# A change to a kernel

A Trainium2 kernel in Tile for eight cores. Each change is traced through the code before it is run; then its result is given, and at the end why.

## The inputs

From the reference program:

~~~python
D_MODEL = 1024
BATCH = 1
SEQ = 256
DEPTH = 1
HEAD_DIM = 64
MOBA_HEADS = D_MODEL // 128
MOBA_WIDTH = MOBA_HEADS * HEAD_DIM
DIFF_HEADS = D_MODEL // 256
DIFF_QK_WIDTH = DIFF_HEADS * 2 * HEAD_DIM
DIFF_VDIM = 2 * HEAD_DIM
DIFF_WIDTH = DIFF_HEADS * DIFF_VDIM
MIX_WIDTH = MOBA_WIDTH + DIFF_WIDTH
IN_WIDTH = 4 * MOBA_WIDTH + 2 * DIFF_QK_WIDTH + 2 * DIFF_WIDTH
MOBA_BLOCK = 256
MOBA_TOPK = 3
MOBA_QCHUNK = 32
DIFF_QBLOCK = 128
NORM_EPS = 1e-6
NEG_INF = -1e30
kernel_name = "hymba_moba_diffattn_alibi_block"
_drawn_inputs = setup_float32
def setup_float32(seed: int = 0) -> dict:
    key = jax.random.key(0)
    ks = jax.random.split(key, 13)
    f32 = jnp.float32
    nrm = lambda k, shape: jax.random.normal(k, shape, dtype=f32)
    return {
        "x": nrm(ks[0], (BATCH, SEQ, D_MODEL)),
        "norm_g": 1.0 + 0.02 * nrm(ks[1], (DEPTH, D_MODEL)),
        "w_in": nrm(ks[2], (DEPTH, D_MODEL, IN_WIDTH)) * D_MODEL ** -0.5,
        "moba_q_norm": 1.0 + 0.02 * nrm(ks[3], (DEPTH, HEAD_DIM)),
        "moba_k_norm": 1.0 + 0.02 * nrm(ks[4], (DEPTH, HEAD_DIM)),
        "diff_q_norm": 1.0 + 0.02 * nrm(ks[5], (DEPTH, HEAD_DIM)),
        "diff_k_norm": 1.0 + 0.02 * nrm(ks[6], (DEPTH, HEAD_DIM)),
        "lambda_q1": 0.1 * nrm(ks[7], (DEPTH, HEAD_DIM)),
        "lambda_k1": 0.1 * nrm(ks[8], (DEPTH, HEAD_DIM)),
        "lambda_q2": 0.1 * nrm(ks[9], (DEPTH, HEAD_DIM)),
        "lambda_k2": 0.1 * nrm(ks[10], (DEPTH, HEAD_DIM)),
        "diff_subln": 1.0 + 0.02 * nrm(ks[11], (DEPTH, DIFF_VDIM)),
        "w_out": nrm(ks[12], (DEPTH, MIX_WIDTH, D_MODEL)) * MIX_WIDTH ** -0.5,
    }
def setup_float32(seed=0):
    import zlib
    import numpy as np
    out = dict(_drawn_inputs(seed))
    spreads = {}
    factors = {'norm_g': 4.009,
     'moba_q_norm': 8.0,
     'moba_k_norm': 8.0,
     'diff_q_norm': 8.0,
     'diff_k_norm': 8.0,
     'lambda_q1': 25.992,
     'lambda_k1': 40.624,
     'lambda_q2': 21.78,
     'lambda_k2': 32.977,
     'diff_subln': 24.467}
    for name, (base, spread) in spreads.items():
        noise = np.random.default_rng([zlib.crc32(name.encode()), seed]).standard_normal(out[name].shape)
        drawn = base * np.exp(spread * noise) if base else spread * noise
        out[name] = __import__('jax').numpy.asarray(drawn.astype(out[name].dtype))
    for name, factor in factors.items():
        out[name] = (out[name] * factor).astype(out[name].dtype)
    return out
def setup_inputs():
    return {k: jnp.asarray(v).astype(jnp.bfloat16) for k, v in setup_float32(0).items()}
~~~

## The kernel

This version passes the check below.

~~~python
import numpy as np
import concourse.bass as bass
from concourse import mybir
BF = mybir.dt.bfloat16
F16 = mybir.dt.float16
F32 = mybir.dt.float32
ALU = mybir.AluOpType
ACT = mybir.ActivationFunctionType
AX = mybir.AxisListType
ET = mybir.EngineType
GROUPS = [list(range(8))]
EPS = 1e-6
LAMBDA_INIT = 0.2
NEG = -1e30
def input_shard_spec():
    return {
        "w_in": (None, None, "core_a"),
        "w_out": (None, None, ("core_a", "core_b", "hbm")),
    }
def _core_table():
    rows = np.zeros((8, 128, 8), np.float32)
    for i in range(8):
        f, j = divmod(i, 4)
        if f == 0:
            s0, s1 = 2.0 ** -(2 * j + 1), 2.0 ** -(2 * j + 2)
        else:
            s0 = s1 = 2.0 ** (-2.0 * (j + 1))
        rows[i, :, 0] = f
        rows[i, :, 1] = 1 - f
        rows[i, :, 2] = s0
        rows[i, :, 3] = s1
        rows[i, :, 4] = f / 128.0
        rows[i, :, 5] = f * EPS + (1 - f)
    return rows
def kernel(tc, ins, outs):
    nc = tc.nc
    table = nc.inline_tensor(_core_table(), name="core_table")
    with (
        tc.sbuf_pool(name="sb", bufs=1) as sb,
        tc.psum_pool(name="ps", bufs=1) as ps,
        tc.manual_schedule(engines={ET.PE, ET.Activation, ET.DVE, ET.SP, ET.Pool}),
    ):
        _body(tc, nc, ins, outs, table, sb, ps)
def _body(tc, nc, ins, outs, table, sb, ps):
    x, w_in, w_out, out = ins["x"], ins["w_in"], ins["w_out"], outs[0]
    V, S, P, T = nc.vector, nc.scalar, nc.gpsimd, nc.tensor
    x_sb = sb.tile([128, 2, 1024], BF, name="x_sb")
    for t in range(2):
        nc.sync.dma_start(out=x_sb[:, t, :], in_=x[0, t * 128:(t + 1) * 128, :])
    S.preload_act_table_set("natural_log_exp_and_others")
    g8 = sb.tile([128, 8], BF, name="g8")
    S.dma_start(out=g8[:], in_=ins["norm_g"][0].rearrange("(p c) -> p c", c=8))
    pid_a = S.partition_id()
    j_a = S.snap(pid_a % 4)
    pid_s = nc.sync.partition_id()
    j_s = nc.sync.snap(pid_s % 4)
    wv = w_in[0].rearrange("(p c) (s j e) -> p c s j e", c=8, s=4, j=4)
    w_sb = sb.tile([128, 4, 8, 128], BF, name="w_sb")
    def load_w(eng, j, s, c0, c1):
        eng.dma_start(out=w_sb[:, s, c0:c1, :], in_=wv[:, c0:c1, s, bass.ds(j, 1), :].rearrange("p c o e -> p c (o e)"))
    load_w(S, j_a, 1, 0, 8)
    load_w(nc.sync, j_s, 0, 0, 4)
    load_w(nc.sync, j_s, 0, 4, 8)
    load_w(nc.sync, j_s, 3, 0, 8)
    load_w(nc.sync, j_s, 2, 0, 8)
    wo = sb.tile([128, 8, 128], BF, name="wo")
    nc.sync.dma_start(out=wo[:], in_=w_out[0].rearrange("(r p) e -> p r e", p=128))
    zero = sb.tile([128, 128], BF, name="zero")
    V.memset(zero[:], 0.0)
    blk = sb.tile([128, 128], BF, name="blk")
    V.memset(blk[:], 0.0)
    V.memset(blk[0:64, 0:64], 1.0)
    V.memset(blk[64:128, 64:128], 1.0)
    ones = sb.tile([128, 128], BF, name="ones")
    V.memset(ones[:], 1.0)
    row1 = sb.tile([1, 128], F32, name="row1")
    V.memset(row1[:], 1.0)
    cb = sb.tile([128, 2], F32, name="cb")
    V.memset(cb[:, 0:1], EPS)
    V.memset(cb[:, 1:2], 64.0 * EPS)
    pid_v = V.partition_id()
    ident = sb.tile([128, 128], F16, name="ident")
    P.memset(ident[:], 1.0)
    P.affine_select(out=ident[:], in_=ident[:], pattern=[[-1, 128]], compare_op=ALU.is_equal, fill=0.0, base=0, channel_multiplier=1)
    rows = sb.tile([5, 128], BF, name="rows")
    for r, nm_ in enumerate(("moba_q_norm", "moba_k_norm", "diff_q_norm", "diff_k_norm")):
        P.dma_start(out=rows[r:r + 1, :].rearrange("o (h d) -> o h d", h=2), in_=ins[nm_][:, :].unsqueeze(1).to_broadcast([1, 2, 64]))
    P.dma_start(out=rows[4:5, :], in_=ins["diff_subln"][:, :])
    pid_p = P.partition_id()
    ct = sb.tile([128, 8], F32, name="ct")
    P.dma_start(out=ct[:], in_=table[bass.ds(pid_p, 1), :, :].rearrange("o p k -> (o p) k"))
    lamv = sb.tile([1, 4, 64], BF, name="lamv")
    for r, nm_ in enumerate(("lambda_q1", "lambda_k1", "lambda_q2", "lambda_k2")):
        P.dma_start(out=lamv[:, r, :], in_=ins[nm_][:, :])
    dist = sb.tile([128, 256], F32, name="dist")
    P.iota(dist[:], pattern=[[1, 256]], base=-128, channel_multiplier=-1, allow_small_or_imprecise_dtypes=True)
    bias = sb.tile([128, 2, 256], BF, name="bias")
    for c in range(2):
        P.tensor_scalar(out=bias[:, c, :], in0=dist[:], scalar1=ct[:, 2 + c:3 + c], scalar2=1.0, op0=ALU.mult, op1=ALU.mult)
        P.affine_select(out=bias[:, c, 128:256], in_=bias[:, c, 128:256], pattern=[[-1, 128]],
                        compare_op=ALU.is_ge, fill=NEG, base=0, channel_multiplier=1)
    warm_ps = ps.tile([128, 128], F32, name="warm_ps", tag="W")
    def warm(n):
        for _ in range(n):
            T.matmul(warm_ps[:], zero[:], zero[:], start=True, stop=True)
    warm(34)
    sp = sb.tile([128, 2, 2], F32, name="sp")
    junk = sb.tile([128, 2, 1024], BF, name="junk")
    rstd = sb.tile([128, 2], F32, name="rstd")
    xn = sb.tile([128, 2, 1024], F16, name="xn")
    xT = sb.tile([128, 8, 256], F16, name="xT")
    xT_ps = [ps.tile([128, 8, 128], F16, name=f"xT_ps{t}", tag=f"T{t}") for t in range(2)]
    g8f = sb.tile([128, 8], F32, name="g8f")
    for t in range(2):
        S.activation(junk[:, t, 0:512], x_sb[:, t, 0:512], ACT.Square, accum_out=sp[:, t, 0:1])
        V.scalar_tensor_tensor(out=junk[:, t, 512:1024], in0=x_sb[:, t, 512:1024], scalar=1.0 / 1024.0, in1=x_sb[:, t, 512:1024],
                               op0=ALU.mult, op1=ALU.mult, accum_out=sp[:, t, 1:2])
        V.tensor_scalar(out=sp[:, t, 1:2], in0=sp[:, t, 1:2], scalar1=EPS, scalar2=None, op0=ALU.add)
        S.activation(rstd[:, t:t + 1], sp[:, t, 0:1], ACT.Ln, scale=1.0 / 1024.0, bias=sp[:, t, 1:2])
        S.activation(rstd[:, t:t + 1], rstd[:, t:t + 1], ACT.Exp, scale=-0.5)
    V.tensor_copy(g8f[:], g8[:])
    for t in range(2):
        V.tensor_scalar(out=xn[:, t, :], in0=x_sb[:, t, :], scalar1=rstd[:, t:t + 1], scalar2=None, op0=ALU.mult)
    for t in range(2):
        xnv = xn[:, t, :].rearrange("p (d c) -> p c d", c=8)
        sl = slice(t * 128, (t + 1) * 128)
        for c in (0, 1, 2, 5, 6, 3, 4, 7):
            T.transpose(xT_ps[t][:, c, :], xnv[:, c, :], ident[:])
        for a, b in ((0, 3), (3, 5)):
            V.tensor_tensor(out=xT[:, a:b, sl], in0=xT_ps[t][:, a:b, :], in1=g8f[:, a:b].unsqueeze(2).to_broadcast([128, b - a, 128]), op=ALU.mult)
        for c in (5, 6, 7):
            S.activation(xT[:, c, sl], xT_ps[t][:, c, :], ACT.Copy, scale=g8f[:, c:c + 1])
    ORDER = (0, 1, 2, 5, 6, 3, 4, 7)
    small_ps = ps.tile([128, 8], F32, name="small_ps", tag="V")
    T.matmul(small_ps[:, 0:5], rows[:, :], ident[0:5, 0:5], start=True, stop=True)
    cols = sb.tile([128, 5], F32, name="cols")
    V.tensor_copy(cols[:], small_ps[:, 0:5])
    gains = sb.tile([128, 4], F32, name="gains")
    gqk = sb.tile([128, 1], F32, name="gqk")
    hgain = sb.tile([128, 1], F32, name="hgain")
    V.tensor_tensor(out=gains[:, 0:1], in0=cols[:, 0:1], in1=cols[:, 1:2], op=ALU.mult)
    V.tensor_tensor(out=gains[:, 1:2], in0=cols[:, 2:3], in1=cols[:, 3:4], op=ALU.mult)
    V.tensor_tensor(out=gains[:, 0:1], in0=gains[:, 0:1], in1=ct[:, 1:2], op=ALU.mult)
    V.scalar_tensor_tensor(out=gqk[:], in0=gains[:, 1:2], scalar=ct[:, 0:1], in1=gains[:, 0:1], op0=ALU.mult, op1=ALU.add)
    V.tensor_scalar(out=gains[:, 2:3], in0=cols[:, 4:5], scalar1=ct[:, 0:1], scalar2=(1.0 - LAMBDA_INIT), op0=ALU.mult, op1=ALU.mult)
    V.tensor_tensor(out=hgain[:], in0=gains[:, 2:3], in1=ct[:, 1:2], op=ALU.add)
    ss_ps = [ps.tile([128, 256], F32, name=f"ss_ps{i}", tag=("SS", "T0")[i]) for i in range(2)]
    sq = sb.tile([128, 2, 256], BF, name="sq")
    rs = sb.tile([128, 2, 256], F32, name="rs")
    kT = sb.tile([128, 256], F16, name="kT")
    qT = sb.tile([128, 256], F16, name="qT")
    k_ps = ps.tile([128, 256], F32, name="k_ps", tag="K")
    q_ps = ps.tile([128, 256], F32, name="q_ps", tag="Q")
    g_ps = ps.tile([128, 256], F32, name="g_ps", tag="G")
    def proj(pt, s, cs):
        for c in cs:
            T.matmul(pt[:], w_sb[:, s, c, :], xT[:, c, :], start=(c == cs[0] and pt_first[s]), stop=(c == cs[-1] and pt_last[s]))
    pt_first, pt_last = {1: True, 0: True, 3: True}, {1: True, 0: False, 3: False}
    proj(k_ps, 1, ORDER)
    S.activation(sq[:, 0, :], k_ps[:], ACT.Square)
    proj(q_ps, 0, (0, 1, 2, 3))
    T.matmul(ss_ps[0][:], blk[:], sq[:, 0, :], start=True, stop=True)
    S.activation(rs[:, 0, :], ss_ps[0][:], ACT.Ln, scale=1.0 / 64.0, bias=cb[:, 0:1])
    S.activation(rs[:, 0, :], rs[:, 0, :], ACT.Exp, scale=-0.5)
    V.scalar_tensor_tensor(out=kT[:], in0=k_ps[:], scalar=gqk[:, 0:1], in1=rs[:, 0, :], op0=ALU.mult, op1=ALU.mult)
    pt_first[0], pt_last[0] = False, True
    proj(q_ps, 0, (4, 5, 6, 7))
    S.activation(sq[:, 1, :], q_ps[:], ACT.Square)
    proj(g_ps, 3, (0, 1, 2, 3))
    T.matmul(ss_ps[1][:], blk[:], sq[:, 1, :], start=True, stop=True)
    S.activation(rs[:, 1, :], ss_ps[1][:], ACT.Ln, scale=1.0, bias=cb[:, 1:2])
    S.activation(rs[:, 1, :], rs[:, 1, :], ACT.Exp, scale=-0.5)
    V.tensor_tensor(out=qT[:], in0=q_ps[:], in1=rs[:, 1, :], op=ALU.mult)
    s_ps, p_sb = {}, {}
    for t in (0, 1):
        kn = 128 * (t + 1)
        p_sb[t] = sb.tile([128, 2, 256], F16, name=f"p_sb{t}")
        for c in range(2):
            s_ps[t, c] = ps.tile([128, 256], F32, name=f"s{t}{c}", tag=("T1", "SS", "T0", "K")[2 * t + c])
    def score_bias(t, c):
        kn = 128 * (t + 1)
        T.matmul(s_ps[t, c][:, 0:kn], ident[:], bias[:, c, 256 - kn:256], start=True, stop=False)
    def score(t, c):
        kn = 128 * (t + 1)
        T.matmul(s_ps[t, c][:, 0:kn], qT[c * 64:(c + 1) * 64, t * 128:(t + 1) * 128], kT[c * 64:(c + 1) * 64, 0:kn], start=False, stop=True)
    score_bias(0, 0)
    score_bias(0, 1)
    pt_first[3], pt_last[3] = False, True
    proj(g_ps, 3, (4, 5, 6, 7))
    ga = sb.tile([128, 256], F32, name="ga")
    gs = sb.tile([128, 256], F32, name="gs")
    S.activation(ga[:], g_ps[:], ACT.Abs)
    S.activation(ga[:], ga[:], ACT.Exp, scale=-1.0)
    S.activation(ga[:], ga[:], ACT.Ln, bias=1.0)
    score_bias(1, 0)
    score_bias(1, 1)
    for t, c in ((0, 0), (0, 1), (1, 0), (1, 1)):
        score(t, c)
    lj = sb.tile([1, 2, 64], F32, name="lj")
    ld = sb.tile([1, 2], F32, name="ld")
    le = sb.tile([1, 2], F32, name="le")
    nl1 = sb.tile([1, 1], F32, name="nl1")
    lv = lamv[:].rearrange("p (h o) d -> p h o d", o=2)
    P.tensor_tensor(out=lj[:], in0=lv[:, :, 0, :], in1=lv[:, :, 1, :], op=ALU.mult)
    V.reduce_sum(ld[:], lj[:], axis=AX.X)
    S.activation(le[:], ld[:], ACT.Exp)
    P.tensor_scalar(out=nl1[:], in0=le[:, 1:2], scalar1=le[:, 0:1], scalar2=-LAMBDA_INIT, op0=ALU.subtract, op1=ALU.add)
    T.matmul(small_ps[:, 5:6], row1[:], nl1[:], start=True, stop=True)
    v_ps = ps.tile([128, 2, 128], F32, name="v_ps", tag="W")
    vs = sb.tile([128, 2, 2, 128], BF, name="vs")
    for t in range(2):
        for c in range(8):
            T.matmul(v_ps[:, t, :], xT[:, c, t * 128:(t + 1) * 128], w_sb[:, 2, c, :], start=(c == 0), stop=(c == 7))
    nm = sb.tile([128, 2, 2], F32, name="nm")
    rsum = sb.tile([128, 2, 2], F32, name="rsum")
    for t in (0, 1):
        kn = 128 * (t + 1)
        for c in range(2):
            V.tensor_reduce(out=nm[:, t, c:c + 1], in_=s_ps[t, c][:, 0:kn], axis=AX.X, op=ALU.max, negate=True)
            S.activation(p_sb[t][:, c, 0:kn], s_ps[t, c][:, 0:kn], ACT.Exp, bias=nm[:, t, c:c + 1], accum_out=rsum[:, t, c:c + 1])
    al = sb.tile([128, 4], F32, name="al")
    nlam = sb.tile([128, 1], F32, name="nlam")
    inv = sb.tile([128, 1], F32, name="inv")
    oeps = sb.tile([128, 1], F32, name="oeps")
    alt = sb.tile([128, 2, 2, 64], F32, name="alt")
    V.tensor_tensor(out=nlam[:], in0=small_ps[:, 5:6], in1=ct[:, 0:1], op=ALU.mult)
    V.tensor_scalar(out=inv[:], in0=nlam[:], scalar1=-1.0, scalar2=1.0, op0=ALU.mult, op1=ALU.max)
    V.tensor_tensor(out=inv[:], in0=inv[:], in1=nlam[:], op=ALU.max)
    V.reciprocal(inv[:], inv[:])
    P.tensor_copy(al[:, 0:1], inv[:])
    P.tensor_tensor(out=al[:, 1:2], in0=inv[:], in1=ct[:, 0:1], op=ALU.mult)
    P.tensor_tensor(out=al[:, 2:3], in0=nlam[:], in1=inv[:], op=ALU.mult)
    P.tensor_tensor(out=al[:, 3:4], in0=al[:, 2:3], in1=ct[:, 1:2], op=ALU.add)
    for i in range(4):
        P.tensor_copy(alt[:, i // 2, i % 2, :], al[:, i:i + 1].to_broadcast([128, 64]))
    P.tensor_tensor(out=oeps[:], in0=inv[:], in1=inv[:], op=ALU.mult)
    P.tensor_tensor(out=oeps[:], in0=oeps[:], in1=ct[:, 5:6], op=ALU.mult)
    pT_ps = [ps.tile([128, 2, 2, 128], F16, name=f"pT_ps{t}", tag=("Q", "V")[t]) for t in range(2)]
    pT = [sb.tile([128, 2, 2, 128], F16, name=f"pT{t}") for t in range(2)]
    def norm_transpose(t, c):
        kn = 128 * (t + 1)
        V.reciprocal(rsum[:, t, c:c + 1], rsum[:, t, c:c + 1])
        V.tensor_scalar(out=p_sb[t][:, c, 0:kn], in0=p_sb[t][:, c, 0:kn], scalar1=rsum[:, t, c:c + 1], scalar2=None, op0=ALU.mult)
        for kb in range(t + 1):
            T.transpose(pT_ps[t][:, c, kb, :], p_sb[t][:, c, kb * 128:(kb + 1) * 128], ident[:])
    norm_transpose(0, 0)
    norm_transpose(0, 1)
    V.tensor_copy(pT[0][:, :, 0, :], pT_ps[0][:, :, 0, :])
    norm_transpose(1, 0)
    norm_transpose(1, 1)
    for c in range(2):
        V.tensor_tensor(out=vs[:, c, :, :], in0=v_ps[:], in1=alt[:, c, :, :].rearrange("p h d -> p (h d)").unsqueeze(1).to_broadcast([128, 2, 128]), op=ALU.mult)
    S.copy(pT[1][:], pT_ps[1][:])
    V.scalar_tensor_tensor(out=ga[:], in0=g_ps[:], scalar=0.0, in1=ga[:], op0=ALU.min, op1=ALU.subtract)
    S.activation(ga[:], ga[:], ACT.Exp)
    V.tensor_tensor(out=gs[:], in0=g_ps[:], in1=ga[:], op=ALU.mult)
    every = [sb.tile([128, 8, 128], BF, name=f"every{t}") for t in range(2)]
    yall = [sb.tile([128, 8, 128], BF, name=f"yall{t}") for t in range(2)]
    osq = sb.tile([128, 2, 128], BF, name="osq")
    og = sb.tile([128, 2, 128], F32, name="og")
    ors = sb.tile([128, 2, 128], F32, name="ors")
    mixT = [sb.tile([128, 128], BF, name=f"mixT{t}") for t in range(2)]
    y = [sb.tile([128, 128], BF, name=f"y{t}") for t in range(2)]
    with tc.collective(replica_groups=GROUPS, shared_outs=[b[:] for b in every + yall], sems=4) as cc:
        for t in range(2):
            o_ps = ps.tile([128, 128], F32, name=f"o_ps{t}", tag=("T1", "T0")[t])
            n = 2 * (t + 1)
            for i in range(n):
                c, kb = i % 2, i // 2
                T.matmul(o_ps[:], vs[:, c, kb, :], pT[t][:, c, kb, :], start=(i == 0), stop=(i == n - 1))
            S.activation(osq[:, t, :], o_ps[:], ACT.Square)
            V.scalar_tensor_tensor(out=og[:, t, :], in0=o_ps[:], scalar=hgain[:, 0:1], in1=gs[:, t * 128:(t + 1) * 128], op0=ALU.mult, op1=ALU.mult)
            os_ps = ps.tile([128, 128], F32, name=f"os_ps{t}", tag=("SS", "K")[t])
            T.matmul(os_ps[:], ones[:], osq[:, t, :], start=True, stop=True)
            S.activation(ors[:, t, :], os_ps[:], ACT.Ln, scale=ct[:, 4:5], bias=oeps[:, 0:1])
            S.activation(ors[:, t, :], ors[:, t, :], ACT.Exp, scale=-0.5)
            V.tensor_tensor(out=mixT[t][:], in0=og[:, t, :], in1=ors[:, t, :], op=ALU.mult)
            inc = cc.remote_dma_broadcast_einops(every[t][:], mixT[t][:], remote_sem=cc.sems[t], repeat="R p f -> S p R f")
        for t in range(2):
            cc.wait_inc(cc.sems[t], inc, acquire=[every[t][:]])
            y_ps = ps.tile([128, 128], F32, name=f"y_ps{t}", tag=("Q", "V")[t])
            for r in range(8):
                T.matmul(y_ps[:], every[t][:, r, :], wo[:, r, :], start=(r == 0), stop=(r == 7))
            V.tensor_tensor(out=y[t][:], in0=y_ps[:], in1=x_sb[:, t, bass.ds(pid_v * 128, 128)], op=ALU.add)
            inc = cc.remote_dma_broadcast_einops(yall[t][:], y[t][:], remote_sem=cc.sems[2 + t], repeat="R p f -> S p R f")
        for t in range(2):
            cc.wait_inc(cc.sems[2 + t], inc, acquire=[yall[t][:]])
    for t in range(2):
        nc.sync.dma_start(out=out[0, t * 128:(t + 1) * 128, :], in_=yall[t][:].rearrange("p r e -> p (r e)"))
~~~

## The check

Each version is built for the chip and then run in the instruction-level simulator with its race detector on. The run must end, and the outputs must be finite and agree with the reference within bounds. A version can fail by a data race, a semaphore race, a deadlock, NaN or inf, wrong values, a read of memory that it has not written, or a refusal by the build. The simulator fills memory that was never written with NaN and refuses most reads of bytes that still belong to an earlier tile. Tile gives a tile its slot at its first write; tiles of one tag take their slots in the order in which the code first writes them, while other ready work may be reordered; a deadlock over slots is found when the kernel is built.

## Change 1, to the kernel above

~~~diff
--- before.py
+++ after.py
@@ -4,6 +4,7 @@
 BF = mybir.dt.bfloat16
 F16 = mybir.dt.float16
 F32 = mybir.dt.float32
+F32R = mybir.dt.float32r
 ALU = mybir.AluOpType
 ACT = mybir.ActivationFunctionType
 AX = mybir.AxisListType
@@ -44,25 +45,30 @@
 def _body(tc, nc, ins, outs, table, sb, ps):
     x, w_in, w_out, out = ins["x"], ins["w_in"], ins["w_out"], outs[0]
     V, S, P, T = nc.vector, nc.scalar, nc.gpsimd, nc.tensor
+    S.preload_act_table_set("natural_log_exp_and_others")
     x_sb = sb.tile([128, 2, 1024], BF, name="x_sb")
     for t in range(2):
         nc.sync.dma_start(out=x_sb[:, t, :], in_=x[0, t * 128:(t + 1) * 128, :])
-    S.preload_act_table_set("natural_log_exp_and_others")
     g8 = sb.tile([128, 8], BF, name="g8")
-    S.dma_start(out=g8[:], in_=ins["norm_g"][0].rearrange("(p c) -> p c", c=8))
+    nc.sync.dma_start(out=g8[:], in_=ins["norm_g"][0].rearrange("(p c) -> p c", c=8))
+    lamv = sb.tile([1, 4, 64], BF, name="lamv")
+    for r, nm_ in enumerate(("lambda_q1", "lambda_k1", "lambda_q2", "lambda_k2")):
+        nc.sync.dma_start(out=lamv[:, r, :], in_=ins[nm_][:, :])
     pid_a = S.partition_id()
     j_a = S.snap(pid_a % 4)
     pid_s = nc.sync.partition_id()
     j_s = nc.sync.snap(pid_s % 4)
     wv = w_in[0].rearrange("(p c) (s j e) -> p c s j e", c=8, s=4, j=4)
-    w_sb = sb.tile([128, 4, 8, 128], BF, name="w_sb")
-    def load_w(eng, j, s, c0, c1):
-        eng.dma_start(out=w_sb[:, s, c0:c1, :], in_=wv[:, c0:c1, s, bass.ds(j, 1), :].rearrange("p c o e -> p c (o e)"))
-    load_w(S, j_a, 1, 0, 8)
-    load_w(nc.sync, j_s, 0, 0, 4)
-    load_w(nc.sync, j_s, 0, 4, 8)
-    load_w(nc.sync, j_s, 3, 0, 8)
-    load_w(nc.sync, j_s, 2, 0, 8)
+    wqk = sb.tile([128, 2, 8, 128], BF, name="wqk")
+    wvg = sb.tile([128, 8, 2, 128], BF, name="wvg")
+    def load_w(eng, j, s, dst):
+        eng.dma_start(out=dst, in_=wv[:, :, s, bass.ds(j, 1), :].rearrange("p c o e -> p c (o e)"))
+    load_w(S, j_a, 1, wqk[:, 1, :, :])
+    load_w(S, j_a, 0, wqk[:, 0, :, :])
+    ct = sb.tile([128, 8], F32, name="ct")
+    nc.sync.dma_start(out=ct[:], in_=table[bass.ds(pid_s, 1), :, :].rearrange("o p k -> (o p) k"))
+    load_w(nc.sync, j_s, 2, wvg[:, :, 0, :])
+    load_w(nc.sync, j_s, 3, wvg[:, :, 1, :])
     wo = sb.tile([128, 8, 128], BF, name="wo")
     nc.sync.dma_start(out=wo[:], in_=w_out[0].rearrange("(r p) e -> p r e", p=128))
     zero = sb.tile([128, 128], BF, name="zero")
@@ -71,8 +77,6 @@
     V.memset(blk[:], 0.0)
     V.memset(blk[0:64, 0:64], 1.0)
     V.memset(blk[64:128, 64:128], 1.0)
-    ones = sb.tile([128, 128], BF, name="ones")
-    V.memset(ones[:], 1.0)
     row1 = sb.tile([1, 128], F32, name="row1")
     V.memset(row1[:], 1.0)
     cb = sb.tile([128, 2], F32, name="cb")
@@ -86,143 +90,163 @@
     for r, nm_ in enumerate(("moba_q_norm", "moba_k_norm", "diff_q_norm", "diff_k_norm")):
         P.dma_start(out=rows[r:r + 1, :].rearrange("o (h d) -> o h d", h=2), in_=ins[nm_][:, :].unsqueeze(1).to_broadcast([1, 2, 64]))
     P.dma_start(out=rows[4:5, :], in_=ins["diff_subln"][:, :])
-    pid_p = P.partition_id()
-    ct = sb.tile([128, 8], F32, name="ct")
-    P.dma_start(out=ct[:], in_=table[bass.ds(pid_p, 1), :, :].rearrange("o p k -> (o p) k"))
-    lamv = sb.tile([1, 4, 64], BF, name="lamv")
-    for r, nm_ in enumerate(("lambda_q1", "lambda_k1", "lambda_q2", "lambda_k2")):
-        P.dma_start(out=lamv[:, r, :], in_=ins[nm_][:, :])
     dist = sb.tile([128, 256], F32, name="dist")
     P.iota(dist[:], pattern=[[1, 256]], base=-128, channel_multiplier=-1, allow_small_or_imprecise_dtypes=True)
+    P.affine_select(out=dist[:, 128:256], in_=dist[:, 128:256], pattern=[[-1, 128]], compare_op=ALU.is_ge, fill=NEG, base=0, channel_multiplier=1)
     bias = sb.tile([128, 2, 256], BF, name="bias")
     for c in range(2):
         P.tensor_scalar(out=bias[:, c, :], in0=dist[:], scalar1=ct[:, 2 + c:3 + c], scalar2=1.0, op0=ALU.mult, op1=ALU.mult)
-        P.affine_select(out=bias[:, c, 128:256], in_=bias[:, c, 128:256], pattern=[[-1, 128]],
-                        compare_op=ALU.is_ge, fill=NEG, base=0, channel_multiplier=1)
-    warm_ps = ps.tile([128, 128], F32, name="warm_ps", tag="W")
-    def warm(n):
-        for _ in range(n):
-            T.matmul(warm_ps[:], zero[:], zero[:], start=True, stop=True)
-    warm(34)
-    sp = sb.tile([128, 2, 2], F32, name="sp")
-    junk = sb.tile([128, 2, 1024], BF, name="junk")
-    rstd = sb.tile([128, 2], F32, name="rstd")
-    xn = sb.tile([128, 2, 1024], F16, name="xn")
-    xT = sb.tile([128, 8, 256], F16, name="xT")
-    xT_ps = [ps.tile([128, 8, 128], F16, name=f"xT_ps{t}", tag=f"T{t}") for t in range(2)]
-    g8f = sb.tile([128, 8], F32, name="g8f")
-    for t in range(2):
-        S.activation(junk[:, t, 0:512], x_sb[:, t, 0:512], ACT.Square, accum_out=sp[:, t, 0:1])
-        V.scalar_tensor_tensor(out=junk[:, t, 512:1024], in0=x_sb[:, t, 512:1024], scalar=1.0 / 1024.0, in1=x_sb[:, t, 512:1024],
-                               op0=ALU.mult, op1=ALU.mult, accum_out=sp[:, t, 1:2])
-        V.tensor_scalar(out=sp[:, t, 1:2], in0=sp[:, t, 1:2], scalar1=EPS, scalar2=None, op0=ALU.add)
-        S.activation(rstd[:, t:t + 1], sp[:, t, 0:1], ACT.Ln, scale=1.0 / 1024.0, bias=sp[:, t, 1:2])
-        S.activation(rstd[:, t:t + 1], rstd[:, t:t + 1], ACT.Exp, scale=-0.5)
-    V.tensor_copy(g8f[:], g8[:])
-    for t in range(2):
-        V.tensor_scalar(out=xn[:, t, :], in0=x_sb[:, t, :], scalar1=rstd[:, t:t + 1], scalar2=None, op0=ALU.mult)
-    for t in range(2):
-        xnv = xn[:, t, :].rearrange("p (d c) -> p c d", c=8)
-        sl = slice(t * 128, (t + 1) * 128)
-        for c in (0, 1, 2, 5, 6, 3, 4, 7):
-            T.transpose(xT_ps[t][:, c, :], xnv[:, c, :], ident[:])
-        for a, b in ((0, 3), (3, 5)):
-            V.tensor_tensor(out=xT[:, a:b, sl], in0=xT_ps[t][:, a:b, :], in1=g8f[:, a:b].unsqueeze(2).to_broadcast([128, b - a, 128]), op=ALU.mult)
-        for c in (5, 6, 7):
-            S.activation(xT[:, c, sl], xT_ps[t][:, c, :], ACT.Copy, scale=g8f[:, c:c + 1])
-    ORDER = (0, 1, 2, 5, 6, 3, 4, 7)
-    small_ps = ps.tile([128, 8], F32, name="small_ps", tag="V")
-    T.matmul(small_ps[:, 0:5], rows[:, :], ident[0:5, 0:5], start=True, stop=True)
-    cols = sb.tile([128, 5], F32, name="cols")
-    V.tensor_copy(cols[:], small_ps[:, 0:5])
-    gains = sb.tile([128, 4], F32, name="gains")
-    gqk = sb.tile([128, 1], F32, name="gqk")
-    hgain = sb.tile([128, 1], F32, name="hgain")
-    V.tensor_tensor(out=gains[:, 0:1], in0=cols[:, 0:1], in1=cols[:, 1:2], op=ALU.mult)
-    V.tensor_tensor(out=gains[:, 1:2], in0=cols[:, 2:3], in1=cols[:, 3:4], op=ALU.mult)
-    V.tensor_tensor(out=gains[:, 0:1], in0=gains[:, 0:1], in1=ct[:, 1:2], op=ALU.mult)
-    V.scalar_tensor_tensor(out=gqk[:], in0=gains[:, 1:2], scalar=ct[:, 0:1], in1=gains[:, 0:1], op0=ALU.mult, op1=ALU.add)
-    V.tensor_scalar(out=gains[:, 2:3], in0=cols[:, 4:5], scalar1=ct[:, 0:1], scalar2=(1.0 - LAMBDA_INIT), op0=ALU.mult, op1=ALU.mult)
-    V.tensor_tensor(out=hgain[:], in0=gains[:, 2:3], in1=ct[:, 1:2], op=ALU.add)
-    ss_ps = [ps.tile([128, 256], F32, name=f"ss_ps{i}", tag=("SS", "T0")[i]) for i in range(2)]
-    sq = sb.tile([128, 2, 256], BF, name="sq")
-    rs = sb.tile([128, 2, 256], F32, name="rs")
-    kT = sb.tile([128, 256], F16, name="kT")
-    qT = sb.tile([128, 256], F16, name="qT")
-    k_ps = ps.tile([128, 256], F32, name="k_ps", tag="K")
-    q_ps = ps.tile([128, 256], F32, name="q_ps", tag="Q")
-    g_ps = ps.tile([128, 256], F32, name="g_ps", tag="G")
-    def proj(pt, s, cs):
-        for c in cs:
-            T.matmul(pt[:], w_sb[:, s, c, :], xT[:, c, :], start=(c == cs[0] and pt_first[s]), stop=(c == cs[-1] and pt_last[s]))
-    pt_first, pt_last = {1: True, 0: True, 3: True}, {1: True, 0: False, 3: False}
-    proj(k_ps, 1, ORDER)
-    S.activation(sq[:, 0, :], k_ps[:], ACT.Square)
-    proj(q_ps, 0, (0, 1, 2, 3))
-    T.matmul(ss_ps[0][:], blk[:], sq[:, 0, :], start=True, stop=True)
-    S.activation(rs[:, 0, :], ss_ps[0][:], ACT.Ln, scale=1.0 / 64.0, bias=cb[:, 0:1])
-    S.activation(rs[:, 0, :], rs[:, 0, :], ACT.Exp, scale=-0.5)
-    V.scalar_tensor_tensor(out=kT[:], in0=k_ps[:], scalar=gqk[:, 0:1], in1=rs[:, 0, :], op0=ALU.mult, op1=ALU.mult)
-    pt_first[0], pt_last[0] = False, True
-    proj(q_ps, 0, (4, 5, 6, 7))
-    S.activation(sq[:, 1, :], q_ps[:], ACT.Square)
-    proj(g_ps, 3, (0, 1, 2, 3))
-    T.matmul(ss_ps[1][:], blk[:], sq[:, 1, :], start=True, stop=True)
-    S.activation(rs[:, 1, :], ss_ps[1][:], ACT.Ln, scale=1.0, bias=cb[:, 1:2])
-    S.activation(rs[:, 1, :], rs[:, 1, :], ACT.Exp, scale=-0.5)
-    V.tensor_tensor(out=qT[:], in0=q_ps[:], in1=rs[:, 1, :], op=ALU.mult)
-    s_ps, p_sb = {}, {}
-    for t in (0, 1):
-        kn = 128 * (t + 1)
-        p_sb[t] = sb.tile([128, 2, 256], F16, name=f"p_sb{t}")
-        for c in range(2):
-            s_ps[t, c] = ps.tile([128, 256], F32, name=f"s{t}{c}", tag=("T1", "SS", "T0", "K")[2 * t + c])
-    def score_bias(t, c):
-        kn = 128 * (t + 1)
-        T.matmul(s_ps[t, c][:, 0:kn], ident[:], bias[:, c, 256 - kn:256], start=True, stop=False)
-    def score(t, c):
-        kn = 128 * (t + 1)
-        T.matmul(s_ps[t, c][:, 0:kn], qT[c * 64:(c + 1) * 64, t * 128:(t + 1) * 128], kT[c * 64:(c + 1) * 64, 0:kn], start=False, stop=True)
-    score_bias(0, 0)
-    score_bias(0, 1)
-    pt_first[3], pt_last[3] = False, True
-    proj(g_ps, 3, (4, 5, 6, 7))
-    ga = sb.tile([128, 256], F32, name="ga")
-    gs = sb.tile([128, 256], F32, name="gs")
-    S.activation(ga[:], g_ps[:], ACT.Abs)
-    S.activation(ga[:], ga[:], ACT.Exp, scale=-1.0)
-    S.activation(ga[:], ga[:], ACT.Ln, bias=1.0)
-    score_bias(1, 0)
-    score_bias(1, 1)
-    for t, c in ((0, 0), (0, 1), (1, 0), (1, 1)):
-        score(t, c)
     lj = sb.tile([1, 2, 64], F32, name="lj")
     ld = sb.tile([1, 2], F32, name="ld")
     le = sb.tile([1, 2], F32, name="le")
     nl1 = sb.tile([1, 1], F32, name="nl1")
     lv = lamv[:].rearrange("p (h o) d -> p h o d", o=2)
     P.tensor_tensor(out=lj[:], in0=lv[:, :, 0, :], in1=lv[:, :, 1, :], op=ALU.mult)
+    wps = ps.tile([128, 512], F32, name="wps", tag="W")
+    warm_ps, small_ps = wps[:, 0:128], wps[:, 128:136]
+    def warm(n):
+        for _ in range(n):
+            T.matmul(warm_ps, zero[:], zero[:], start=True, stop=True)
+    warm(34)
+    sp = sb.tile([128, 2, 2], F32, name="sp")
+    junk = sb.tile([128, 2, 1024], BF, name="junk")
+    rstd = sb.tile([128, 2], F32, name="rstd")
+    diag = sb.tile([128, 2, 128], BF, name="diag")
+    xT = sb.tile([128, 8, 256], F16, name="xT")
+    xa_ps = [ps.tile([128, 4, 128], F32, name=f"xa_ps{t}", tag=f"A{t}") for t in range(2)]
+    xb_ps = [ps.tile([128, 4, 128], F32, name=f"xb_ps{t}", tag=f"B{t}") for t in range(2)]
+    g8f = sb.tile([128, 8], F32, name="g8f")
+    CUT = (624, 512)
+    def sumsq_act(t):
+        S.activation(junk[:, t, 0:CUT[t]], x_sb[:, t, 0:CUT[t]], ACT.Square, accum_out=sp[:, t, 0:1])
+    def rsqrt_act(t):
+        S.activation(rstd[:, t:t + 1], sp[:, t, 0:1], ACT.Ln, scale=1.0 / 1024.0, bias=sp[:, t, 1:2])
+        S.activation(rstd[:, t:t + 1], rstd[:, t:t + 1], ACT.Exp, scale=-0.5)
+    def sumsq_dve(t):
+        V.scalar_tensor_tensor(out=junk[:, t, CUT[t]:1024], in0=x_sb[:, t, CUT[t]:1024], scalar=1.0 / 1024.0, in1=x_sb[:, t, CUT[t]:1024],
+                               op0=ALU.mult, op1=ALU.mult, accum_out=sp[:, t, 1:2])
+        V.tensor_scalar(out=sp[:, t, 1:2], in0=sp[:, t, 1:2], scalar1=EPS, scalar2=None, op0=ALU.add)
+    def mkdiag(t):
+        V.tensor_scalar(out=diag[:, t, :], in0=ident[:], scalar1=rstd[:, t:t + 1], scalar2=None, op0=ALU.mult)
+    def x_transpose(t):
+        xv = x_sb[:, t, :].rearrange("p (d c) -> p c d", c=8)
+        for c in (0, 1, 2, 3, 5, 6, 4, 7):
+            dst = xa_ps[t][:, c, :] if c < 4 else xb_ps[t][:, c - 4, :]
+            T.matmul(dst, xv[:, c, :], diag[:, t, :], start=True, stop=True)
+    def x_evac_dve(t):
+        sl = slice(t * 128, (t + 1) * 128)
+        V.tensor_tensor(out=xT[:, 0:4, sl], in0=xa_ps[t][:], in1=g8f[:, 0:4].unsqueeze(2).to_broadcast([128, 4, 128]), op=ALU.mult)
+        V.tensor_scalar(out=xT[:, 4, sl], in0=xb_ps[t][:, 0, :], scalar1=g8f[:, 4:5], scalar2=None, op0=ALU.mult)
+    def x_evac_act(t):
+        sl = slice(t * 128, (t + 1) * 128)
+        for c in (5, 6, 7):
+            S.activation(xT[:, c, sl], xb_ps[t][:, c - 4, :], ACT.Copy, scale=g8f[:, c:c + 1])
+    sumsq_act(0)
+    sumsq_dve(0)
+    V.tensor_copy(g8f[:], g8[:])
+    rsqrt_act(0)
+    sumsq_act(1)
+    mkdiag(0)
+    sumsq_dve(1)
+    rsqrt_act(1)
+    x_transpose(0)
+    warm(8)
+    x_evac_act(0)
+    V.tensor_tensor(out=xT[:, 0:4, 0:128], in0=xa_ps[0][:], in1=g8f[:, 0:4].unsqueeze(2).to_broadcast([128, 4, 128]), op=ALU.mult)
+    mkdiag(1)
+    V.tensor_scalar(out=xT[:, 4, 0:128], in0=xb_ps[0][:, 0, :], scalar1=g8f[:, 4:5], scalar2=None, op0=ALU.mult)
+    x_transpose(1)
+    x_evac_act(1)
+    x_evac_dve(1)
+    kq_ps = ps.tile([128, 2, 256], F32, name="kq_ps", tag="C")
+    ORDER = (5, 6, 0, 1, 2, 3, 7, 4)
+    def proj_t(s, t):
+        sl = slice(t * 128, (t + 1) * 128)
+        for c in ORDER:
+            T.matmul(kq_ps[:, s, sl], wqk[:, s, c, :], xT[:, c, sl], start=(c == ORDER[0]), stop=(c == ORDER[-1]))
+    proj_t(1, 0)
+    T.matmul(small_ps[:, 0:5], rows[:, :], ident[0:5, 0:5], start=True, stop=True)
+    cols = sb.tile([128, 5], F32, name="cols")
+    gains = sb.tile([128, 4], F32, name="gains")
+    gqk = sb.tile([128, 1], F32, name="gqk")
+    hgain = sb.tile([128, 1], F32, name="hgain")
+    V.tensor_copy(cols[:], small_ps[:, 0:5])
+    V.tensor_tensor(out=gains[:, 0:1], in0=cols[:, 0:1], in1=cols[:, 1:2], op=ALU.mult)
+    V.tensor_tensor(out=gains[:, 1:2], in0=cols[:, 2:3], in1=cols[:, 3:4], op=ALU.mult)
+    V.tensor_scalar(out=gains[:, 2:3], in0=cols[:, 4:5], scalar1=ct[:, 0:1], scalar2=(1.0 - LAMBDA_INIT), op0=ALU.mult, op1=ALU.mult)
+    V.tensor_tensor(out=gains[:, 0:1], in0=gains[:, 0:1], in1=ct[:, 1:2], op=ALU.mult)
+    V.tensor_tensor(out=hgain[:], in0=gains[:, 2:3], in1=ct[:, 1:2], op=ALU.add)
+    V.scalar_tensor_tensor(out=gqk[:], in0=gains[:, 1:2], scalar=ct[:, 0:1], in1=gains[:, 0:1], op0=ALU.mult, op1=ALU.add)
     V.reduce_sum(ld[:], lj[:], axis=AX.X)
+    proj_t(1, 1)
+    ss_ps = ps.tile([128, 2, 256], F32, name="ss_ps", tag="E")
+    sq = sb.tile([128, 2, 256], BF, name="sq")
+    rs = sb.tile([128, 2, 256], F32, name="rs")
+    kT = sb.tile([128, 256], F16, name="kT")
+    qT = sb.tile([128, 256], F16, name="qT")
+    TS = (slice(0, 128), slice(128, 256))
+    S.activation(sq[:, 1, :], kq_ps[:, 1, :], ACT.Square)
+    proj_t(0, 0)
+    T.matmul(ss_ps[:, 1, :], blk[:], sq[:, 1, :], start=True, stop=True)
+    proj_t(0, 1)
+    S.activation(sq[:, 0, TS[0]], kq_ps[:, 0, TS[0]], ACT.Square)
+    S.activation(rs[:, 1, :], ss_ps[:, 1, :], ACT.Ln, scale=1.0 / 64.0, bias=cb[:, 0:1])
+    S.activation(sq[:, 0, TS[1]], kq_ps[:, 0, TS[1]], ACT.Square)
+    S.activation(rs[:, 1, :], rs[:, 1, :], ACT.Exp, scale=-0.5)
+    T.matmul(ss_ps[:, 0, TS[0]], blk[:], sq[:, 0, TS[0]], start=True, stop=True)
+    T.matmul(ss_ps[:, 0, TS[1]], blk[:], sq[:, 0, TS[1]], start=True, stop=True)
+    V.scalar_tensor_tensor(out=kT[:], in0=kq_ps[:, 1, :], scalar=gqk[:, 0:1], in1=rs[:, 1, :], op0=ALU.mult, op1=ALU.mult)
+    for t in range(2):
+        S.activation(rs[:, 0, TS[t]], ss_ps[:, 0, TS[t]], ACT.Ln, scale=1.0, bias=cb[:, 1:2])
+        S.activation(rs[:, 0, TS[t]], rs[:, 0, TS[t]], ACT.Exp, scale=-0.5)
+        V.tensor_tensor(out=qT[:, TS[t]], in0=kq_ps[:, 0, TS[t]], in1=rs[:, 0, TS[t]], op=ALU.mult)
     S.activation(le[:], ld[:], ACT.Exp)
     P.tensor_scalar(out=nl1[:], in0=le[:, 1:2], scalar1=le[:, 0:1], scalar2=-LAMBDA_INIT, op0=ALU.subtract, op1=ALU.add)
+    s_ps = [ps.tile([128, 2, 128 * (t + 1)], F32, name=f"s_ps{t}", tag=f"A{t}") for t in range(2)]
+    p_sb = [sb.tile([128, 2, 128 * (t + 1)], F16, name=f"p_sb{t}") for t in range(2)]
+    def score_bias(t):
+        T.matmul(s_ps[t][:], ident[:], bias[:, :, 128 - t * 128:256], start=True, stop=False)
+    def score(t, c):
+        kn = 128 * (t + 1)
+        T.matmul(s_ps[t][:, c, :], qT[c * 64:(c + 1) * 64, TS[t]], kT[c * 64:(c + 1) * 64, 0:kn], start=False, stop=True)
+    for t in range(2):
+        score_bias(t)
+    vg_ps = ps.tile([128, 2, 256], F32, name="vg_ps", tag="D")
+    def proj_vg(t):
+        for c in range(8):
+            T.matmul(vg_ps[:, t, :], xT[:, c, TS[t]], wvg[:, c, :, :].rearrange("p s e -> p (s e)"), start=(c == 0), stop=(c == 7))
+    score(0, 0)
+    score(0, 1)
+    score(1, 0)
+    score(1, 1)
+    proj_vg(0)
+    proj_vg(1)
     T.matmul(small_ps[:, 5:6], row1[:], nl1[:], start=True, stop=True)
-    v_ps = ps.tile([128, 2, 128], F32, name="v_ps", tag="W")
-    vs = sb.tile([128, 2, 2, 128], BF, name="vs")
-    for t in range(2):
-        for c in range(8):
-            T.matmul(v_ps[:, t, :], xT[:, c, t * 128:(t + 1) * 128], w_sb[:, 2, c, :], start=(c == 0), stop=(c == 7))
+    gm = sb.tile([128, 2, 128], F32, name="gm")
+    gs = sb.tile([128, 2, 128], F32, name="gs")
     nm = sb.tile([128, 2, 2], F32, name="nm")
     rsum = sb.tile([128, 2, 2], F32, name="rsum")
-    for t in (0, 1):
-        kn = 128 * (t + 1)
-        for c in range(2):
-            V.tensor_reduce(out=nm[:, t, c:c + 1], in_=s_ps[t, c][:, 0:kn], axis=AX.X, op=ALU.max, negate=True)
-            S.activation(p_sb[t][:, c, 0:kn], s_ps[t, c][:, 0:kn], ACT.Exp, bias=nm[:, t, c:c + 1], accum_out=rsum[:, t, c:c + 1])
+    dg = sb.tile([128, 2, 2, 128], F16, name="dg")
+    pT_ps = [ps.tile([128, 2, t + 1, 128], F32, name=f"pT_ps{t}", tag=f"B{t}") for t in range(2)]
+    pT = [sb.tile([128, 2, t + 1, 128], F16, name=f"pT{t}") for t in range(2)]
+    def softmax(t, c):
+        V.tensor_reduce(out=nm[:, t, c:c + 1], in_=s_ps[t][:, c, :], axis=AX.X, op=ALU.max, negate=True)
+        S.activation(p_sb[t][:, c, :], s_ps[t][:, c, :], ACT.Exp, bias=nm[:, t, c:c + 1], accum_out=rsum[:, t, c:c + 1])
+    def norm_transpose(t, c):
+        V.reciprocal(rsum[:, t, c:c + 1], rsum[:, t, c:c + 1])
+        V.tensor_scalar(out=dg[:, t, c, :], in0=ident[:], scalar1=rsum[:, t, c:c + 1], scalar2=None, op0=ALU.mult)
+        for kb in range(t + 1):
+            T.matmul(pT_ps[t][:, c, kb, :], p_sb[t][:, c, kb * 128:(kb + 1) * 128], dg[:, t, c, :], start=True, stop=True)
     al = sb.tile([128, 4], F32, name="al")
     nlam = sb.tile([128, 1], F32, name="nlam")
     inv = sb.tile([128, 1], F32, name="inv")
     oeps = sb.tile([128, 1], F32, name="oeps")
     alt = sb.tile([128, 2, 2, 64], F32, name="alt")
+    vs = sb.tile([128, 2, 2, 128], BF, name="vs")
+    softmax(0, 0)
+    softmax(0, 1)
+    softmax(1, 0)
+    softmax(1, 1)
     V.tensor_tensor(out=nlam[:], in0=small_ps[:, 5:6], in1=ct[:, 0:1], op=ALU.mult)
     V.tensor_scalar(out=inv[:], in0=nlam[:], scalar1=-1.0, scalar2=1.0, op0=ALU.mult, op1=ALU.max)
     V.tensor_tensor(out=inv[:], in0=inv[:], in1=nlam[:], op=ALU.max)
@@ -235,53 +259,54 @@
         P.tensor_copy(alt[:, i // 2, i % 2, :], al[:, i:i + 1].to_broadcast([128, 64]))
     P.tensor_tensor(out=oeps[:], in0=inv[:], in1=inv[:], op=ALU.mult)
     P.tensor_tensor(out=oeps[:], in0=oeps[:], in1=ct[:, 5:6], op=ALU.mult)
-    pT_ps = [ps.tile([128, 2, 2, 128], F16, name=f"pT_ps{t}", tag=("Q", "V")[t]) for t in range(2)]
-    pT = [sb.tile([128, 2, 2, 128], F16, name=f"pT{t}") for t in range(2)]
-    def norm_transpose(t, c):
-        kn = 128 * (t + 1)
-        V.reciprocal(rsum[:, t, c:c + 1], rsum[:, t, c:c + 1])
-        V.tensor_scalar(out=p_sb[t][:, c, 0:kn], in0=p_sb[t][:, c, 0:kn], scalar1=rsum[:, t, c:c + 1], scalar2=None, op0=ALU.mult)
-        for kb in range(t + 1):
-            T.transpose(pT_ps[t][:, c, kb, :], p_sb[t][:, c, kb * 128:(kb + 1) * 128], ident[:])
     norm_transpose(0, 0)
     norm_transpose(0, 1)
-    V.tensor_copy(pT[0][:, :, 0, :], pT_ps[0][:, :, 0, :])
+    V.tensor_scalar(out=gm[:], in0=vg_ps[:, :, 128:256], scalar1=-40.0, scalar2=None, op0=ALU.max)
+    S.activation(gm[:], gm[:], ACT.Exp, scale=-1.0)
+    S.activation(gm[:], gm[:], ACT.Ln, bias=1.0)
+    S.activation(gm[:], gm[:], ACT.Exp, scale=-1.0)
+    V.tensor_copy(pT[0][:], pT_ps[0][:])
     norm_transpose(1, 0)
     norm_transpose(1, 1)
     for c in range(2):
-        V.tensor_tensor(out=vs[:, c, :, :], in0=v_ps[:], in1=alt[:, c, :, :].rearrange("p h d -> p (h d)").unsqueeze(1).to_broadcast([128, 2, 128]), op=ALU.mult)
-    S.copy(pT[1][:], pT_ps[1][:])
-    V.scalar_tensor_tensor(out=ga[:], in0=g_ps[:], scalar=0.0, in1=ga[:], op0=ALU.min, op1=ALU.subtract)
-    S.activation(ga[:], ga[:], ACT.Exp)
-    V.tensor_tensor(out=gs[:], in0=g_ps[:], in1=ga[:], op=ALU.mult)
+        V.tensor_tensor(out=vs[:, c, :, :], in0=vg_ps[:, :, 0:128], in1=alt[:, c, :, :].rearrange("p h d -> p (h d)").unsqueeze(1).to_broadcast([128, 2, 128]), op=ALU.mult)
+    V.tensor_copy(pT[1][:, 0, :, :], pT_ps[1][:, 0, :, :])
+    S.copy(pT[1][:, 1, :, :], pT_ps[1][:, 1, :, :])
+    V.tensor_tensor(out=gs[:], in0=vg_ps[:, :, 128:256], in1=gm[:], op=ALU.mult)
     every = [sb.tile([128, 8, 128], BF, name=f"every{t}") for t in range(2)]
     yall = [sb.tile([128, 8, 128], BF, name=f"yall{t}") for t in range(2)]
     osq = sb.tile([128, 2, 128], BF, name="osq")
-    og = sb.tile([128, 2, 128], F32, name="og")
-    ors = sb.tile([128, 2, 128], F32, name="ors")
+    og = sb.tile([128, 2, 128], F32R, name="og")
+    oss = sb.tile([128, 2], F32, name="oss")
+    od = sb.tile([128, 2, 128], F32R, name="od")
     mixT = [sb.tile([128, 128], BF, name=f"mixT{t}") for t in range(2)]
     y = [sb.tile([128, 128], BF, name=f"y{t}") for t in range(2)]
+    o_ps = ps.tile([128, 2, 128], F32, name="o_ps", tag="E")
+    m_ps = ps.tile([128, 2, 128], F32, name="m_ps", tag="C")
+    y_ps = ps.tile([128, 2, 128], F32, name="y_ps", tag="A0")
+    def values(t):
+        n = 2 * (t + 1)
+        for i in range(n):
+            c, kb = i // (t + 1), i % (t + 1)
+            T.matmul(o_ps[:, t, :], pT[t][:, c, kb, :], vs[:, c, kb, :], start=(i == 0), stop=(i == n - 1))
+        S.activation(osq[:, t, :], o_ps[:, t, :], ACT.Square, accum_out=oss[:, t:t + 1])
+        V.tensor_tensor(out=og[:, t, :], in0=o_ps[:, t, :], in1=gs[:, t, :], op=ALU.mult)
+        S.activation(oss[:, t:t + 1], oss[:, t:t + 1], ACT.Ln, scale=ct[:, 4:5], bias=oeps[:, 0:1])
+        S.activation(oss[:, t:t + 1], oss[:, t:t + 1], ACT.Exp, scale=-0.5)
+        V.tensor_scalar(out=od[:, t, :], in0=ident[:], scalar1=oss[:, t:t + 1], scalar2=None, op0=ALU.mult)
+    def mix(t):
+        T.matmul(m_ps[:, t, :], og[:, t, :], od[:, t, :], start=True, stop=True)
+        V.tensor_scalar(out=mixT[t][:], in0=m_ps[:, t, :], scalar1=hgain[:, 0:1], scalar2=None, op0=ALU.mult)
     with tc.collective(replica_groups=GROUPS, shared_outs=[b[:] for b in every + yall], sems=4) as cc:
         for t in range(2):
-            o_ps = ps.tile([128, 128], F32, name=f"o_ps{t}", tag=("T1", "T0")[t])
-            n = 2 * (t + 1)
-            for i in range(n):
-                c, kb = i % 2, i // 2
-                T.matmul(o_ps[:], vs[:, c, kb, :], pT[t][:, c, kb, :], start=(i == 0), stop=(i == n - 1))
-            S.activation(osq[:, t, :], o_ps[:], ACT.Square)
-            V.scalar_tensor_tensor(out=og[:, t, :], in0=o_ps[:], scalar=hgain[:, 0:1], in1=gs[:, t * 128:(t + 1) * 128], op0=ALU.mult, op1=ALU.mult)
-            os_ps = ps.tile([128, 128], F32, name=f"os_ps{t}", tag=("SS", "K")[t])
-            T.matmul(os_ps[:], ones[:], osq[:, t, :], start=True, stop=True)
-            S.activation(ors[:, t, :], os_ps[:], ACT.Ln, scale=ct[:, 4:5], bias=oeps[:, 0:1])
-            S.activation(ors[:, t, :], ors[:, t, :], ACT.Exp, scale=-0.5)
-            V.tensor_tensor(out=mixT[t][:], in0=og[:, t, :], in1=ors[:, t, :], op=ALU.mult)
+            values(t)
+            mix(t)
             inc = cc.remote_dma_broadcast_einops(every[t][:], mixT[t][:], remote_sem=cc.sems[t], repeat="R p f -> S p R f")
         for t in range(2):
             cc.wait_inc(cc.sems[t], inc, acquire=[every[t][:]])
-            y_ps = ps.tile([128, 128], F32, name=f"y_ps{t}", tag=("Q", "V")[t])
             for r in range(8):
-                T.matmul(y_ps[:], every[t][:, r, :], wo[:, r, :], start=(r == 0), stop=(r == 7))
-            V.tensor_tensor(out=y[t][:], in0=y_ps[:], in1=x_sb[:, t, bass.ds(pid_v * 128, 128)], op=ALU.add)
+                T.matmul(y_ps[:, t, :], every[t][:, r, :], wo[:, r, :], start=(r == 0), stop=(r == 7))
+            V.tensor_tensor(out=y[t][:], in0=y_ps[:, t, :], in1=x_sb[:, t, bass.ds(pid_v * 128, 128)], op=ALU.add)
             inc = cc.remote_dma_broadcast_einops(yall[t][:], y[t][:], remote_sem=cc.sems[2 + t], repeat="R p f -> S p R f")
         for t in range(2):
             cc.wait_inc(cc.sems[2 + t], inc, acquire=[yall[t][:]])
~~~

### Trace

1. Hunks in order.
 - `F32R` is added.
 - The table preload moves up, and `g8` and `lamv` move to the SP queue.
 - `w_sb` is split into `wqk` [128,2,8,128] and `wvg` [128,8,2,128]. `ct` is loaded on SP with `pid_s`. `ones` and `pid_p` go.
 - The causal mask moves from `bias` to `dist`.
 - `warm_ps` and `small_ps` become slices of `wps`, tag W.
 - The x transpose becomes a matmul against `diag`, into `xa_ps`/`xb_ps`, tags A0, A1, B0, B1.
 - k and q share `kq_ps`, tag C. `ss_ps` is one tile, tag E.
 - Scores become `s_ps[t]` [128,2,kn], tag A{t}. v and g share `vg_ps`, tag D.
 - The softmax normalisation moves into a `dg` matmul, `pT_ps` on B{t}.
 - Output is token-major `o_ps` (E), transposed through `m_ps` (C); `y_ps` is on A0.

2. PSUM space. The tags are W, A0, A1, B0, B1, C, D, E, so eight. The largest tiles are `wps` 512×4 = 2048 bytes, `xa_ps` and `xb_ps` 4×128×4 = 2048, `kq_ps`, `ss_ps` and `vg_ps` 2×256×4 = 2048, `s_ps[1]` 2×256×4 = 2048 and `pT_ps1` 2×2×128×4 = 2048. Each fits one bank, and eight banks exist, so the space fits exactly.

3. Slot turnover. A0 goes `xa_ps0`, `s_ps0`, `y_ps`. `xa_ps0` is last read by the `xT[:, 0:4, 0:128]` product, written well before `score_bias(0)`. `s_ps0` is last read by `softmax(0, 1)`, before the `y_ps` matmuls. B{t}: `xb_ps` is last read in the evacuations, before `norm_transpose`. E: `ss_ps` is read by the two Ln calls before `values(0)`. C: `kq_ps` is last read by `qT` before `mix(0)`. Each release precedes the next first write in program order on every queue, so no cycle appears.

4. Names and first reads. `ct` is written by the SP DMA before the Pool `tensor_scalar`; `lamv` by four SP DMAs before `lj`; `wvg` by two DMAs covering slots 0 and 1. `pid_p` had only the `ct` load as user, and `ones` only the removed `os_ps` matmul. `zero`, `blk`, `row1` and `cb` remain. All bytes have writers.

5. x path. For t=0, c=0, `xv[:, 0, :]` is [128 tokens, 128] and `diag` is diag(rstd), so the output is x transposed and scaled. c=3 goes to `xa_ps` index 3, c=4 to `xb_ps` index 0, c=7 to index 3. DVE evacuates 0..3 and 4, ACT evacuates 5..7, so all eight chunks are written for both t. `diag` in bf16 rounds rstd by at most about 0.2 to 0.4 percent; q and k are renormalised afterwards. The bounds are not printed, but this is the size of bf16 output rounding.

6. Accumulation bits in `kq_ps`. `proj_t(1,0)` runs eight matmuls, start at c=5 and stop at c=4, into columns 256..383. `proj_t(1,1)` then starts in the same bank and clears its bits, but the first group is already complete and data are kept. The same holds for both q groups, for `vg_ps`, and for `ss_ps`. ACT reads `kq_ps[:, 1, :]` while PE wants `proj_t(0,0)` in that bank: these are two engines on one tensor and bank, which Tile orders. No group is left open across another's start.

7. Mask. Above the diagonal `dist` is -1e30; times the smallest slope 2^-8 it is about -3.9e27, and times 0.5 it is -5e29. Both are finite and give exp 0. `bias[:, :, 128 - t * 128:256]` is [128,2,128] for t=0 and [128,2,256] for t=1, matching `s_ps[t]`; 512 output columns is the limit for one bank and is met.

8. Scores: is it still safe to put both c into one bank? `score_bias(0)` uses K=128 with start=True, setting the bits of all 256 columns. `score(0,0)` reads `qT[0:64, ...]` and `kT[0:64, 0:128]`, so its row tile starts at row 0. `score(0,1)` reads partitions 64..127, so its row tile starts at row 64. Outputs are `s_ps[0][:, 0, :]` and `s_ps[0][:, 1, :]`: columns 0..127 and 128..255 of bank A0, all 128 partitions, hence all four quadrants.

9. Which line orders those two? They stand next to each other:
 `score(0, 0)`
 `score(0, 1)`
 Both are on PE, so no semaphore separates them. The Trainium skill's page on TensorE states that matmuls on distinct row groups run concurrently, starting about 4 ns apart; completion stays in program order, but the streams overlap. Its PSUM page states that two TensorE writes from different row tiles into one bank and quadrant at once raise the collision error, and that software must keep them apart; disjoint columns do not help. Each instruction here streams 128 columns, so an overlap follows.

10. Comparison with the earlier layout. The tag tuple was `("T1", "SS", "T0", "K")[2 * t + c]`, a separate bank per (t, c), so adjacent c=0 and c=1 matmuls never shared one. The change removes that separation. `score(1,0)` and `score(1,1)` repeat it in bank A1 with 256 columns each. Tile gives two PE instructions queue order only, which does not cover different row tiles. This suspicion stays open and becomes a finding: a PSUM bank conflict on every core.

11. Other row-tile neighbours. `T.matmul(small_ps[:, 0:5], rows[:, :], ...)` has K=5, row group 0, alone in bank W after K=128 warm matmuls that also use row group 0. The K=1 matmul into `small_ps[:, 5:6]` also starts at row 0. No disjoint row groups meet there.

12. Softmax, gate and output. `pT_ps = p_sb.T @ diag(1/rsum)` has the right shape: [128,2,1,128] for t=0, [128,2,2,128] for t=1. `values(1)`: i=0..3 gives (c,kb) = (0,0),(0,1),(1,0),(1,1), matching `vs[:, c, kb, :]`. Clamping g at -40 keeps exp at most 2.4e17, and the chain yields the sigmoid. `oss` sums over e per token; with f=0 the scale is 0 and `oeps` is 1, giving 1. `m_ps = og.T @ diag` is [e, token], where `hgain` per partition is right. Both operands are F32R written under that dtype. The values agree.

13. DVE operands: `kT`, `qT`, `og` and `gs` each take one PSUM tensor and one SBUF tensor; Pool touches no PSUM. These are legal.

14. Weighing. The build looks acceptable, and numerics and slots close. A remaining fault is step 9, met at the first score pair: adjacent matmuls from row tiles 0 and 64 into bank A0, with nothing to order their writes. The forecast is a PSUM bank conflict reported as a race; the remaining doubt is whether the detector models concurrent row tiles on one engine.

Verdict before the run: it fails with a data race (chance of passing: 30 in 100).

### Result

The version failed with a data race.

~~~text
concourse.bass_interp.WorkerRaceCondition: Worker process crashed during simulation: 1 (exit code 1), 2 (exit code 1), 3 (exit code 1), 4 (exit code 1), 5 (exit code 1), 6 (exit code 1), 7 (exit code 1), 8 (exit code 1)
Worker 1 raised bass_rust.PsumBankConflict: PSUM bank conflict (core 0): PE WRITE(s_ps0_322) and the earlier PE WRITE(s_ps0_322) both use PSUM bank 1, partitions 0-31, and nothing orders them: the earlier instruction is PE instruction #194 and engine PE is only synchronized with PE instructions through #188. PSUM collision: two Tensor Engine matmuls from different row tiles (stationary operands at SBUF partitions 0 and 64, tiling mode 64x128) write the same PSUM bank quadrant (partitions 0-127 and 0-127) without ordering. The PE array runs different row tiles of one tiling mode concurrently; o [cut]
Prior Instruction I-329 :  PE Matmult out=[dt.float32@s_ps0_322_set:[[256, 128], [1, 128]]] in=[dt.float16@kT_287_set:[[256, 64], [1, 128]], dt.float16@qT_288_set:[[256, 64], [1, 128]]] start_tensor_calc=False stop_tensor_calc=True tile_size=(64, 128) tile_position=(0, 0) ldweights=False  layer=timed_kernel
Current Instruction I-330 :  PE Matmult out=[dt.float32@s_ps0_322_set+128:[[256, 128], [1, 128]]] in=[dt.float16@kT_287_set+16384:[[256, 64], [1, 128]], dt.float16@qT_288_set+16384:[[256, 64], [1, 128]]] start_tensor_calc=False stop_tensor_calc=True tile_size=(64, 128) tile_position=(64, 0) ldweights=False  update:S[PE_88]+=4 layer=timed_kernel
Prior Instruction Traceback:
File "kernel.py", line 44, in kernel
_body(tc, nc, ins, outs, table, sb, ps)
File "kernel.py", line 218, in _body
score(0, 0)
File "kernel.py", line 211, in score
T.matmul(s_ps[t][:, c, :], qT[c * 64:(c + 1) * 64, TS[t]], kT[c * 64:(c + 1) * 64, 0:kn], start=False, stop=T
~~~

## Trying a fix

Step 9 found it. Instruction #194 is `score(0, 0)`, tile_position (0, 0); the current I-330 is `score(0, 1)`, (64, 0). Both write `s_ps0_322` in bank 1. Each c needs its own bank; `score(1, 0)` and `score(1, 1)` repeat the slip.

~~~diff
--- before.py
+++ after.py
@@ -203,11 +203,12 @@
     S.activation(le[:], ld[:], ACT.Exp)
     P.tensor_scalar(out=nl1[:], in0=le[:, 1:2], scalar1=le[:, 0:1], scalar2=-LAMBDA_INIT, op0=ALU.subtract, op1=ALU.add)
-    s_ps = [ps.tile([128, 2, 128 * (t + 1)], F32, name=f"s_ps{t}", tag=f"A{t}") for t in range(2)]
+    s_ps = [[ps.tile([128, 128 * (t + 1)], F32, name=f"s_ps{t}{c}", tag=("A0", "B0", "A1", "B1")[2 * t + c]) for c in range(2)] for t in range(2)]
     p_sb = [sb.tile([128, 2, 128 * (t + 1)], F16, name=f"p_sb{t}") for t in range(2)]
     def score_bias(t):
-        T.matmul(s_ps[t][:], ident[:], bias[:, :, 128 - t * 128:256], start=True, stop=False)
+        for c in range(2):
+            T.matmul(s_ps[t][c][:], ident[:], bias[:, c, 128 - t * 128:256], start=True, stop=False)
     def score(t, c):
         kn = 128 * (t + 1)
-        T.matmul(s_ps[t][:, c, :], qT[c * 64:(c + 1) * 64, TS[t]], kT[c * 64:(c + 1) * 64, 0:kn], start=False, stop=True)
+        T.matmul(s_ps[t][c][:], qT[c * 64:(c + 1) * 64, TS[t]], kT[c * 64:(c + 1) * 64, 0:kn], start=False, stop=True)
     for t in range(2):
         score_bias(t)
@@ -228,9 +229,9 @@
     rsum = sb.tile([128, 2, 2], F32, name="rsum")
     dg = sb.tile([128, 2, 2, 128], F16, name="dg")
-    pT_ps = [ps.tile([128, 2, t + 1, 128], F32, name=f"pT_ps{t}", tag=f"B{t}") for t in range(2)]
+    pT_ps = [ps.tile([128, 2, t + 1, 128], F32, name=f"pT_ps{t}", tag=("C", "E")[t]) for t in range(2)]
     pT = [sb.tile([128, 2, t + 1, 128], F16, name=f"pT{t}") for t in range(2)]
     def softmax(t, c):
-        V.tensor_reduce(out=nm[:, t, c:c + 1], in_=s_ps[t][:, c, :], axis=AX.X, op=ALU.max, negate=True)
-        S.activation(p_sb[t][:, c, :], s_ps[t][:, c, :], ACT.Exp, bias=nm[:, t, c:c + 1], accum_out=rsum[:, t, c:c + 1])
+        V.tensor_reduce(out=nm[:, t, c:c + 1], in_=s_ps[t][c][:], axis=AX.X, op=ALU.max, negate=True)
+        S.activation(p_sb[t][:, c, :], s_ps[t][c][:], ACT.Exp, bias=nm[:, t, c:c + 1], accum_out=rsum[:, t, c:c + 1])
     def norm_transpose(t, c):
         V.reciprocal(rsum[:, t, c:c + 1], rsum[:, t, c:c + 1])
~~~

The four score tiles take A0, B0, A1 and B1, so the `score` matmuls at rows 0 and 64 share no bank. `pT_ps` moves to C and E, between `kq_ps` and `m_ps`, and between `ss_ps` and `o_ps`; every earlier reader precedes the next first write, so no slot cycle arises. Eight banks still suffice. The remaining doubt is a fault in the output part, which the first run never reached, such as the F32R product or the bounds. Chance of passing: 84 in 100.

The patched version passed the check.

The pass confirms separate banks for the four score tiles; the version was not run on a chip. It also bears out the new turns of C and E, though no run tested that move alone. The patch cures the fault. It gives up the packed score tile and its one bias matmul per `t`, and the first `o_ps` write now also waits for both copies out of `pT_ps[1]`. The output part passed as well.

## Why change 1 failed

The deciding rule is in the Trainium skill's PSUM page: different row tiles of one tiling mode run at once and may not write one bank and quadrant together. Tile gives two PE instructions queue order only. The first kernel's tag tuple kept `c = 0` and `c = 1` in separate banks.

The fault is real on trn2 too: the skill records error 1004 measured for such writes at four or more fp32 columns, and these have 128.

The trace in hindsight. The forecast of the trace was right. Step 9 decided it; step 10 found what had protected the first kernel. Step 3 is false in a count: "`ss_ps` is read by the two Ln calls". Three Ln calls read it, one of `ss_ps[:, 1, :]` and two of `ss_ps[:, 0, TS[t]]`; all three stand before `values(0)`, so its conclusion holds. The result settles step 14's doubt whether the detector models concurrent row tiles. The second pair of step 10, `score(1, 0)` and `score(1, 1)` in A1, was not reached in the failing run; the patched version separates it too, into A1 and B1.

To carry over. When a change packs several matmul outputs into one PSUM tile, check the start partitions of their operands: matmuls from different row tiles of one tiling mode that only queue order separates need different banks where they write the same quadrants, even at disjoint columns.
